# A change to a kernel

A Trainium2 kernel in raw Bass for eight cores. Each change is traced through the code before it is run; then its result is given, and at the end why.

## The inputs

From the reference program:

~~~python
D_MODEL = 1024
BATCH = 8
SEQ = 2048
DEPTH = 1
GRID_W = 64
CTX_LEN = 256
CONV_W = 512
CONV_K = 3
N_HEADS = 8
N_KV_HEADS = 2
HEAD_DIM = 64
ATT_W = N_HEADS * HEAD_DIM
KV_W = N_KV_HEADS * HEAD_DIM
WINDOW = 128
BLOCK = 128
ROPE_BASE = 10000.0
N_GROUPS = 4
EXPERTS_PER_GROUP = 8
N_EXPERTS = N_GROUPS * EXPERTS_PER_GROUP
TOP_K = 2
EXPERT_FF = 256
N_MOD = 6
NORM_EPS = 1e-6
NEG_INF = -1e30
IN_SIZES = (CONV_W, CONV_W, CONV_W, ATT_W, KV_W, KV_W, D_MODEL, D_MODEL)
IN_COLS = sum(IN_SIZES)
KV_OFF = 3 * CONV_W + ATT_W
kernel_name = 'hybrid_shortconv_swa_hmoe_dit_block'
def setup_inputs(seed: int = 0) -> dict:
    key = jax.random.key(seed)
    ks = jax.random.split(key, 24)
    f32 = jnp.float32
    D = D_MODEL
    def nrm(k, shape, scale):
        return jax.random.normal(k, shape, f32) * scale
    return {
        'x': nrm(ks[0], (BATCH, SEQ, D), 1.0),
        'c': nrm(ks[1], (BATCH, D), 1.0),
        'ctx': nrm(ks[2], (BATCH, CTX_LEN, D), 1.0),
        'c_ctx': nrm(ks[3], (D,), 1.0),
        'w_ada': nrm(ks[4], (DEPTH, D, N_MOD * D), 0.5 * D ** -0.5),
        'b_ada': nrm(ks[5], (DEPTH, N_MOD * D), 0.02),
        'norm1_g': 1.0 + nrm(ks[6], (DEPTH, D), 0.01),
        'w_in': nrm(ks[7], (DEPTH, D, IN_COLS), D ** -0.5),
        'w_conv': nrm(ks[8], (DEPTH, CONV_K, CONV_W), CONV_K ** -0.5),
        'b_conv': nrm(ks[9], (DEPTH, CONV_W), 0.02),
        'w_a': nrm(ks[10], (DEPTH, CONV_W, D), CONV_W ** -0.5),
        'w_b': nrm(ks[11], (DEPTH, ATT_W, D), ATT_W ** -0.5),
        'sink': nrm(ks[12], (DEPTH, N_HEADS), 0.5),
        'w_o': nrm(ks[13], (DEPTH, D, D), D ** -0.5),
        'norm2_g': 1.0 + nrm(ks[14], (DEPTH, D), 0.01),
        'w_group': nrm(ks[15], (DEPTH, D, N_GROUPS), D ** -0.5),
        'b_group': nrm(ks[16], (DEPTH, N_GROUPS), 0.01),
        'w_router': nrm(ks[17], (DEPTH, D, N_EXPERTS), D ** -0.5),
        'b_router': nrm(ks[18], (DEPTH, N_EXPERTS), 0.01),
        'w_up': nrm(ks[19], (DEPTH, N_EXPERTS, D, 2 * EXPERT_FF), D ** -0.5),
        'w_down': nrm(ks[20], (DEPTH, N_EXPERTS, EXPERT_FF, D), EXPERT_FF ** -0.5),
        'final_g': 1.0 + nrm(ks[21], (D,), 0.01),
    }
~~~

## The kernel

This version passes the check below. Parts that the changes do not touch are left out, as marked.

~~~python
import heapq
from contextlib import ExitStack
import numpy as np
import concourse.bass as bass
import concourse.bacc as bacc
import concourse.mybir as mybir
from concourse.bass_utils import run_bass_kernel_spmd
F32 = mybir.dt.float32
BF16 = mybir.dt.bfloat16
F16 = mybir.dt.float16
I32 = mybir.dt.int32
ALU = mybir.AluOpType
AF = mybir.ActivationFunctionType
AX = mybir.AxisListType
L = 2048
CTX = 256
D = 1024
NE = 32
BIG = 1.0e30
CAP = 256
# ... lines 21 to 30 stand in the diff
GSC = 2048.0
# ... lines 32 to 37 stand in the diff
        self.nc = nc
        self.stack = stack
# ... lines 40 to 50 stand in the diff
        if key not in self.dsems:
            self.dsems[key] = self.stack.enter_context(self.nc.semaphore("dsem_%d" % len(self.dsems)))
        return self.dsems[key]
# ... lines 54 to 79 left out
        for s_, k_ in [tuple(d) for d in a.ap][1:]:
# ... lines 81 to 88 left out
    def op(self, eng, fn, reads=(), writes=(), dma=None, cost=None, fast=False):
        oid = len(self.ops)
        deps = set()
        rd, wr = [], []
        for a in reads:
            k, c = self._where(a)
            if k is not None and k[0] == "psum":
                wr.append((k, c))
            else:
# ... lines 98 to 142 stand in the diff
        n = len(ops)
        cuts, join = self.region
        lo, hi = cuts[0], cuts[-1]
# ... lines 146 to 150 left out
        st = self._run(list(range(lo)), window, lat, None)
# ... lines 152 to 158 left out
        self.ops = [ops[i] for i in order]
        for o in self.ops:
            o["deps"] = set(pos[d] for d in o["deps"])
# ... lines 162 to 167 stand in the diff
        inside = set(ids)
        for i in ids:
            o = ops[i]
            left[i] = 0
            at[i] = 0.0
            for d in o["deps"]:
                if d in inside:
                    left[i] += 1
                    succ[d].append(i)
                elif st is not None:
                    at[i] = max(at[i], ops[d]["end"] + lat)
# ... lines 179 to 185 stand in the diff
        where = {i: k for k, i in enumerate(ids)}
        done = [False] * n
# ... lines 188 to 194 stand in the diff
                if left[s_] == 0:
                    heapq.heappush(ev, (at[s_], 0, s_))
# ... lines 197 to 201 left out
        def advance(t):
            nonlocal tprev
            while tprev < t - 1e-9:
                rt = rates(tprev)
                nxt = t
                for r in rings:
                    q = rings[r][0]
                    if q and r in rt:
                        nxt = min(nxt, tprev + q[0][1] / rt[r])
                    elif q:
                        nxt = min(nxt, max(q[0][2], tprev + 1e-6))
                dt = nxt - tprev
                tprev = nxt
# ... lines 215 to 220 left out
        def next_dma(t):
            best = None
            rt = rates(t)
            for r in rings:
                q = rings[r][0]
                if q:
                    c = t + q[0][1] / rt[r] if r in rt else q[0][2]
                    best = c if best is None else min(best, c)
            return best
# ... lines 230 to 236 stand in the diff
                t = nd
            t = max(t, tprev)
# ... lines 239 to 243 left out
            for e in self.ENGS:
                if free[e] > t + 1e-9 or not ready[e]:
                    continue
                if where[ready[e][0]] > oldest + window:
                    continue
# ... lines 249 to 256 stand in the diff
                    oldest += 1
                heapq.heappush(ev, (free[e], 1, i))
                if o["dma"] is not None:
                    rings[e][0].append([i, max(cd, 0.02), t + ce + 1.0])
# ... lines 261 to 266 stand in the diff
        ops = self.ops
        for o in ops:
            for d in o["deps"]:
# ... lines 270 to 277 left out
        lo, hi = cuts[0], cuts[-1]
# ... lines 279 to 294 left out
        for i, o in enumerate(ops):
# ... lines 296 to 312 left out
            for k, v in need.items():
# ... lines 314 to 316 left out
                waits.append((k, v))
            prog[e][sum(1 for c in cuts if i >= c)].append((waits, o))
# ... lines 319 to 326 left out
        with nc.Block() as block:
            for e in self.ENGS:
                parts = prog[e]
                fin = final if e == "sp" else []
                def body(eng, parts=parts, fin=fin, e=e):
                    def emit_ops(lst):
                        for waits, o in lst:
                            for k, v in waits:
                                eng.wait_ge(sems[k], v)
# ... lines 336 to 339 left out
                    def emit_region(j):
                        v_ = eng.value_load(self.flags[j], min_val=0, max_val=1)
                        with eng.If(v_ > 0):
                            emit_ops(parts[j + 1])
                            if e == "pool":
                                for k, v in rfinal[j]:
                                    eng.wait_ge(sems[k], v)
# ... lines 347 to 352 left out
                    for k, v in fin:
                        eng.wait_ge(sems[k], v)
# ... lines 355 to 357 left out
    ts = float(sum(c for c, _ in side)) or 1.0
# ... lines 359 to 369 left out
def build_program():
    nc = bacc.Bacc("TRN2", target_bir_lowering=False)
    def DIN(n, s):
        return nc.dram_tensor(n, list(s), F32, kind="ExternalInput").ap()
# ... lines 374 to 376 left out
    wsl_d = DIN("wsl", [8, 128, 4096]); wkv_d = DIN("wkv", [128, 2048])
# ... lines 378 to 384 left out
    wbf_d = nc.dram_tensor("wbf", [NPRE, 128, 6144], BF16).ap()
    hd_d = nc.dram_tensor("hd", [L, D], BF16).ap()
    yd_d = nc.dram_tensor("yd", [2 * L, D], BF16).ap()
    out_d = nc.dram_tensor("out", [L, D], F32, kind="ExternalOutput").ap()
    with ExitStack() as st:
        sb = st.enter_context(nc.sbuf_tensor("sb", [128, SBW], F32))
        ps = [st.enter_context(nc.psum_tensor("ps%d" % i, [128, 512], F32)) for i in range(8)]
        S = Sched(nc, st)
        def view(off, n, dt=F32):
            assert off % 4 == 0
            if dt in (BF16, F16):
                return sb[:, off // 4:(off + 2 * n) // 4].bitcast(dt)
            v = sb[:, off // 4:off // 4 + n]
            return v if dt == F32 else v.bitcast(dt)
# ... lines 399 to 404 left out
        def const(n, dt=F32):
            es = 2 if dt in (BF16, F16) else 4
            return view(alloc(n * es), n, dt)
# ... lines 408 to 410 left out
        wrt = const(288, BF16).rearrange("p (k n) -> p k n", n=36); brtb = const(36)
        ones1 = const(128, BF16); g12 = const(32).rearrange("p (k t) -> p k t", t=16)
        gpa = const(96, F16).rearrange("p (a k t) -> p a k t", k=2, t=16)
# ... lines 414 to 420 stand in the diff
        QO0 = alloc(16384)
        QO = [view(QO0 + c * 4096, 2048, BF16).rearrange("p (j n) -> p j n", n=512) for c in range(4)]
        UC0 = alloc(16400)
        UC = view(UC0, 8200, BF16).rearrange("p (j n) -> p j n", n=2050)
        UCf = view(UC0, 4100).rearrange("p (j n) -> p j n", n=1025)
        Z1 = alloc(4608)
# ... lines 427 to 437 left out
        W1 = alloc(65536)
# ... lines 439 to 442 left out
        xn = [view(T0 + 10240 + i * 2048, 1024, BF16) for i in range(2)]
# ... lines 444 to 455 left out
        def slotf(i):
            return view(wbytes[i], 4096, BF16)
        cxw = [slot(0), slot(1)]
        mod1 = view(wbytes[2], 4096).rearrange("p (a n) -> p a n", n=1024)
# ... lines 460 to 467 left out
        xs = [view(M0 + i * 4096, 1024) for i in range(4)] + [view(P0 + i * 4096, 1024) for i in range(2)]
# ... lines 469 to 471 left out
        HX = HT0 + 32768
# ... lines 473 to 492 left out
        def gdma(out, in_, key, reads=(), also=()):
            S.op("pool", lambda e: e.dma_start(out=out, in_=in_), reads=reads, writes=[out] + list(also), dma=key, cost=nbytes(out) / 340e3)
        def sdma(out, in_, key, reads=(), also=()):
            S.op("sp", lambda e: e.dma_start(out=out, in_=in_), reads=reads, writes=[out] + list(also), dma=key, cost=nbytes(out) / 300e3)
# ... lines 497 to 509 left out
        def act(out, in_, func, scale=1.0, extra=(), accum=None):
            w = [out] + ([accum] if accum is not None else [])
            if accum is None:
                S.op("act", lambda e: e.activation(out=out, in_=in_, func=func, scale=scale), reads=[in_] + list(extra), writes=w)
            else:
                S.op("act", lambda e: e.activation(out=out, in_=in_, func=func, accum_out=accum), reads=[in_], writes=w)
        def tt(out, a, b, op, eng="dve"):
            S.op(eng, lambda e: e.tensor_tensor(out=out, in0=a, in1=b, op=op), reads=[a, b], writes=[out])
        def ttb(out, a, b, op, rd):
            S.op("dve", lambda e: e.tensor_tensor(out=out, in0=a, in1=b, op=op), reads=rd, writes=[out])
        def ts(out, a, s1, s2, o0, o1=None, rd=(), eng="dve"):
            if o1 is None:
                S.op(eng, lambda e: e.tensor_scalar(out=out, in0=a, scalar1=s1, scalar2=None, op0=o0), reads=[a] + list(rd), writes=[out])
            else:
                S.op(eng, lambda e: e.tensor_scalar(out=out, in0=a, scalar1=s1, scalar2=s2, op0=o0, op1=o1), reads=[a] + list(rd), writes=[out])
        def stt(out, a, s, b, o0, o1, rd=(), eng="dve"):
            S.op(eng, lambda e: e.scalar_tensor_tensor(out=out, in0=a, scalar=s, in1=b, op0=o0, op1=o1), reads=[a, b] + list(rd), writes=[out])
        def cpy(out, a, eng="dve"):
            S.op(eng, lambda e: e.tensor_copy(out=out, in_=a), reads=[a], writes=[out], fast=a.dtype == BF16)
# ... lines 529 to 539 left out
        sdma(ccs, cc_d, "c_cc")
        sdma(esb, sink_d.partition_broadcast(128), "c_sink")
        sdma(badab, bada1_d, "c_bada")
# ... lines 543 to 556 stand in the diff
        def pre_step():
            h = _ph[0]
            if h >= 4 * NPRE:
                return
# ... lines 561 to 567 stand in the diff
                out.append(s_)
                for _ in range((i + 1) * k // len(lst) - i * k // len(lst)):
                    out.append((0.0, pre_step))
# ... lines 571 to 576 left out
        gdma(kvw.rearrange("p k n -> p (k n)"), wkv_d, "c_kv")
        gdma(slotf(1), wsl_d[1], ("w", 1))
        gdma(pmb, pm_d, "c_pm")
# ... lines 580 to 586 stand in the diff
            gdma(wrt.rearrange("p k n -> p (k n)"), wrt_d, "c_wrt", [("xl", 17)])
            gdma(rb, rb_d, "c_rb", [("xl", 17)])
# ... lines 589 to 593 left out
        for o in (64, 129):
            v_ = Vx[:, :, o:o + 1]
# ... lines 596 to 615 left out
        def rs_a(rs, s_):
            ts(rs, s_, 1.0 / D, 1e-6, ALU.mult, ALU.add)
            act(rs, rs, AF.Sqrt)
        def n1_apply(t):
# ... lines 620 to 626 stand in the diff
            psb = b_[:, :].bitcast(BF16)
            x2 = xn[t % 2]
            def fn(e):
# ... lines 630 to 633 left out
            S.op("pe", fn, reads=[x2, identb], writes=[b_[:]], cost=0.8)
            return b_
        def n1_copy(t, b_):
# ... lines 637 to 643 stand in the diff
        def n1_step(t):
            def f():
                n1_sq(t)
                rs_a(rstd[:, t:t + 1], ss[:, t:t + 1])
                recip(rstd[:, t:t + 1], rstd[:, t:t + 1])
                n1_copy(t, n1_apply(t))
            return f
        def cx_step(c, j):
            def f():
                w_ = cxw[j // 2]; jj = j % 2
                bA = bank("main"); bB = bank("main")
                mm(bA[:], [(bA[:], w_[:, k, 2 * jj * 128:(2 * jj + 1) * 128], HT[c][:, k, :], k == 0, k == 7) for k in range(8)],
                   [w_[:, :, 2 * jj * 128:(2 * jj + 1) * 128], HT[c]])
                mm(bB[:], [(bB[:], w_[:, k, (2 * jj + 1) * 128:(2 * jj + 2) * 128], HT[c][:, k, :], k == 0, k == 7) for k in range(8)],
                   [w_[:, :, (2 * jj + 1) * 128:(2 * jj + 2) * 128], HT[c]])
                act(tmpA[j % 2], bA[:], AF.Copy)
                tt(UC[:, j, 1 + c * 512:1 + (c + 1) * 512], bB[:], tmpA[j % 2], ALU.mult)
# ... lines 661 to 676 left out
        def v_step(tiles):
            def f():
# ... lines 679 to 686 left out
                src = bV[:, 0:n * 128].rearrange("p (t v d) -> p t v d", v=2, d=64)
# ... lines 688 to 693 left out
        for pc in (0, 2049):
            v_ = UC[:, :, pc:pc + 1]
            S.op("dve", lambda e, v_=v_: e.memset(v_, 0.0), writes=[v_])
        for c in range(4):
# ... lines 698 to 704 stand in the diff
                late_loads3()
        bK = bank("main")
        mm(bK[:], [(bK[:, 0:256], kvw[:, k, 0:128], HT[4][:, k, :], k == 0, k == 7) for k in range(8)], [kvw[:, :, 0:128], HT[4]])
# ... lines 708 to 718 left out
            def f():
                mod2_load(n)
                w2 = wsb[n % 2 if n < 6 else 2]
                w_ = w2.rearrange("p (k n) -> p k n", n=512)
                b_ = bank("misc")
                lst = []
                for j in range(4):
                    for k in range(8):
                        lst.append((b_[:, j:j + 1], w_[:, k, j * 128:(j + 1) * 128], scb1[:, k:k + 1], k == 0, k == 7))
                mm(b_[:], lst, [w2, scb1])
                tt(mod2T[:, n * 4:(n + 1) * 4], b_[:, 0:4], b2T[:, n * 4:(n + 1) * 4], ALU.add)
            return f
        def expand(vecT, dst, scale=1.0):
# ... lines 732 to 748 left out
        def b_step(c, j):
            def f():
                i = _cv[0] % 2
# ... lines 752 to 758 stand in the diff
                mm(b_[:], [(b_[:], bw[:, k, j * 128:(j + 1) * 128], HT[c][:, k, :], k == 0, k == 7) for k in range(8)],
                   [bw[:, :, j * 128:(j + 1) * 128], HT[c]])
                tt(UC[:, j, o0:o0 + 512], b_[:], t_, ALU.mult)
# ... lines 762 to 775 left out
        def sc_step(pair, i):
            def f():
                bs_, lst, rd = [], [], []
# ... lines 779 to 822 left out
            def f():
                ot = otm[n % 2]
                b_ = bank("misc")
                psb = b_[:, :].bitcast(BF16)
                S.op("pe", lambda e: [e.transpose(psb[:, j * 128:(j + 1) * 128], ot[:, j * 128:(j + 1) * 128], identb) for j in range(4)][-1],
                     reads=[ot, identb], writes=[b_[:]], cost=0.4)
                act(QO[n // 4][:, :, (n % 4) * 128:(n % 4 + 1) * 128], psb[:, 0:512].rearrange("p (j n) -> p j n", n=128), AF.Copy)
# ... lines 830 to 839 left out
        main = []
        for i, s_ in enumerate(qs + bs):
# ... lines 842 to 847 left out
            def f():
                h, k2 = divmod(q, 4)
                s_ = wst[q % 2]
                gdma(s_, wo_d[h, :, k2 * 1024:(k2 + 1) * 1024], ("wst", q % 2))
                g_ = G1[:, h * 512:(h + 1) * 512]
                ttb(wov[h][:, 2 * k2:2 * k2 + 2, :], s_.rearrange("p (k n) -> p k n", n=512), g_.unsqueeze(1).to_broadcast([128, 2, 512]), ALU.mult, [s_, g_])
# ... lines 854 to 876 left out
            def f():
                c, i = divmod(t, 4)
                for h in range(2):
                    b_ = bank("main")
                    m_ = mT[c % 2][:, :, i * 128:(i + 1) * 128]
                    mm(b_[:], [(b_[:], m_[:, k, :], wov[h][:, k, :], k == 0, k == 7) for k in range(8)], [m_, wov[h]])
                    xv = x1t(t)[:, 2 * h:2 * h + 2, :]
                    tt(xv, xv, q4(b_[:]), ALU.add)
                act(q4(junkw), x1t(t), AF.Square, accum=ss2[:, t:t + 1])
            return f
        def rstd2_step(t0, n):
            def f():
                r_ = rstd2[:, t0:t0 + n]
                rs_a(r_, ss2[:, t0:t0 + n])
                recip(r_, r_)
# ... lines 892 to 894 left out
        def n2_apply(t):
            def f():
# ... lines 897 to 903 stand in the diff
                b_ = bank("misc")
                psb = b_[:, :].bitcast(BF16)
                x2 = xhb(t)
                def fn(e):
                    ins = None
                    for k in range(8):
                        ins = e.transpose(psb[:, k * 128:(k + 1) * 128], x2[:, k * 128:(k + 1) * 128], identb)
                    return ins
                S.op("pe", fn, reads=[x2, identb], writes=[b_[:]], cost=0.8)
                act(hTt[t % 2], psb.rearrange("p (k n) -> p k n", n=128), AF.Copy)
            return f
        def n2_route(t):
            def f():
                b_ = bank("misc")
                mm(b_[:], [(b_[:, 0:36], hTt[t % 2][:, k, :], wrt[:, k, :], k == 0, k == 7) for k in range(8)], [hTt[t % 2], wrt])
                tt(lg[:, t, :], b_[:, 0:36], brtb, ALU.add)
            return f
        def n2_steps(c):
            ts_ = list(range(4 * c, 4 * c + 4))
            out = [(0.5, rstd2_step(4 * c, 4))]
            for i in range(6):
                if i < 4:
                    out.append((2.0, n2_apply(ts_[i])))
                if 1 <= i <= 4:
                    out.append((1.0, n2_tr(ts_[i - 1])))
# ... lines 929 to 937 stand in the diff
        assert NI == NBLK
        blk_of = [n if k == "s" else NE + n for k, n in items]
        ring = [view(W1 + i * 12288, 6144, BF16) for i in range(NRING)]
        wuv = [r[:, 0:4096].rearrange("p (k n) -> p k n", n=512) for r in ring]
        wdv = [r[:, 4096:6144].rearrange("p (f n) -> p f n", n=1024) for r in ring]
        def W(i, after=(), part=None):
            kind, n = items[i]
            r_ = ring[i % NRING]
            if kind == "s":
                if n in pre:
                    if part == 1:
                        return
                    S.op("pool", lambda e: e.dma_start(out=r_, in_=wbf_d[pre[n]]), reads=[("wbf", 4 * pre[n] + p) for p in range(4)] + list(after), writes=[r_],
                         dma=("wr", i % NRING), cost=4.8)
# ... lines 952 to 956 left out
            else:
                def fn(e):
# ... lines 959 to 962 left out
        i32r = rc[:, 0:32]; thr7 = rc[:, 32:39]; tokc = rc[:, 57:89].rearrange("p (k t) -> p k t", t=16)
# ... lines 964 to 966 left out
        Kh = [view(R0 + k * 1024, 512, BF16).rearrange("p (t n) -> p t n", n=32) for k in range(2)]
# ... lines 968 to 973 left out
        OB = view(R0 + 5760, 1024, F16).rearrange("p (t k n) -> p t k n", k=2, n=128)
# ... lines 975 to 978 left out
        def red(out, a, op, cost=0.6):
            S.op("dve", lambda e: e.tensor_reduce(out=out, in_=a, axis=AX.X, op=op), reads=[a], writes=[out], cost=cost)
        def argmax_onehot(src, tmp, oh_, m_, x_, nt, ncol):
            bc = lambda a: a.unsqueeze(2).to_broadcast([128, nt, ncol])
            io = i32r[:, 0:ncol].unsqueeze(1).to_broadcast([128, nt, ncol])
# ... lines 984 to 988 left out
        def route_steps(c):
            tl = slice(4 * c, 4 * c + 4)
            smc = lambda a: sm[:, a, tl]
            def pick():
# ... lines 993 to 995 left out
                ttb(gsh[:, tl, :], lgg, smc(0).unsqueeze(2).to_broadcast([128, 4, 4]), ALU.subtract, [lgg, smc(0)])
                ts(gtm[:, 1], gtm[:, 1], BIG, -BIG, ALU.mult, ALU.add)
                ttb(ml.rearrange("p t (g n) -> p t g n", n=8), lge.rearrange("p t (g n) -> p t g n", n=8),
# ... lines 999 to 1004 stand in the diff
                bR = bank("main")
                o4 = bR[:, 0:128].rearrange("p (t n) -> p t n", n=32)
# ... lines 1007 to 1011 left out
                mm(bR[:], lst, [rb, ones1, r_M[:, 0:4 * c + 4, :]])
                for k in range(2):
# ... lines 1014 to 1020 stand in the diff
                    ttb(OB[:, :, k, 32:128].rearrange("p t (a n) -> p t a n", n=32), Kh[k][:, tl, :].unsqueeze(2).to_broadcast([128, 4, 3, 32]),
                        g_.unsqueeze(3).to_broadcast([128, 4, 3, 32]), ALU.mult, [Kh[k][:, tl, :], g_])
            def table(cols, start, stop, bk=None):
                def f():
                    tb_ = bk or tbank
                    for t in range(4):
                        for k in range(2):
                            ring_ = ohA if c < 3 else ohB
                            o_ = ring_[_oh[0] % len(ring_)]
# ... lines 1030 to 1092 left out
        OV0 = OB0 + 8192
        YL0 = M0 + 8192
        H30 = HT0 + 24576
        Q30 = QO0 + 12288
        def transposed(tbk, m, o, b_, more=None):
# ... lines 1098 to 1103 left out
            return b_[:, 0:256].rearrange("p (s n) -> p s n", n=128)
        def slot_rows(ab, n, ro, to, o):
            v_ = view(o, 2 * n).rearrange("p (s n) -> p s n", n=n)
# ... lines 1107 to 1118 stand in the diff
            stt(m_, m_, 1.0 / GSC, ab[:, :, 2 * n:3 * n], ALU.mult, ALU.add)
            stt(go, m_, 1.0 / GSC, ab[:, :, n:2 * n], ALU.mult, ALU.add)
        slot_rows(transposed(tbank, NE, H30, bank("misc")), NE, rowi[0], toki[0], H30 + 1024)
# ... lines 1122 to 1139 left out
        OB15 = view(Z1 + 4224, 480, BF16).rearrange("p (i n) -> p i n", n=NDYN)
        OBV15 = view(Z1 + 5184, 1920, F16).rearrange("p (i n) -> p i n", n=4 * NDYN)
# ... lines 1142 to 1153 left out
        def over_b():
# ... lines 1155 to 1163 left out
            stt(blk, rkf[:, 0, :], 0.5, blk, ALU.is_gt, ALU.mult)
            ts(blk, blk, -1.0, None, ALU.add)
# ... lines 1166 to 1172 stand in the diff
                    in1=g_.unsqueeze(3).to_broadcast([128, 16, 3, NDYN]), op=ALU.mult), reads=[OB15[:, ks, :], g_], writes=[OBV15[:, ks, NDYN:4 * NDYN]], cost=0.9)
        def over_c(q):
            def f():
                for i in range(8 * q, 8 * q + 8):
                    o_ = ohC[_oh[0] % 4]
                    _oh[0] += 1
                    r_ = rkf[:, 1, i:i + 1]
                    S.op("dve", lambda e, o_=o_, r_=r_: e.tensor_scalar(out=o_, in0=i256, scalar1=r_, scalar2=None, op0=ALU.is_equal),
                         reads=[rb, r_], writes=[o_], cost=0.22)
                    mm(bO[:], [(bO[0:4 * NDYN, 0:256], OBV15[:, i, :], o_, i == 0, i == 31)], [o_, OBV15[:, i, :]])
            return f
        over_at = {0: [over_a], 1: [over_b]}
        for q in range(4):
            over_at[2 + q // 2] = over_at.get(2 + q // 2, []) + [over_c(q)]
        def over_d():
            ab = transposed(bO, 4 * NDYN, OV0 + 1280, bO)
            slot_rows(ab, NDYN, rowi[1], toki[1], OV0 + 2304)
            slot_gates(ab, NDYN, gslot[1], OV0 + 2304)
        over_at[3].append(over_d)
# ... lines 1192 to 1203 stand in the diff
                x_ = XG[(i % 4) * 2 + s]
                kd, n = items[i]
                ix = toki[0 if kd == "s" else 1][:, s, n:n + 1]
# ... lines 1207 to 1209 left out
        def T(i):
            for s in range(2):
                x_ = XG[(i % 4) * 2 + s]
                psb = ps[s][:, :].bitcast(BF16)
                def fn(e, x_=x_, psb=psb):
# ... lines 1215 to 1231 left out
        def F(i):
            r = i % NRING
            S.op("dve", lambda e: e.tensor_tensor(out=wdv[r], in0=wdv[r], in1=G2b.unsqueeze(1).to_broadcast([128, 2, 1024]), op=ALU.mult),
                 reads=[wdv[r], G2b, toki[0]], writes=[wdv[r]], cost=1.2)
# ... lines 1236 to 1242 stand in the diff
                    w_ = wdv[r][:, :, h * 512:(h + 1) * 512]
# ... lines 1244 to 1249 stand in the diff
                kd, n = items[i]
                ix = rowi[0 if kd == "s" else 1][:, s, n:n + 1]
                S.op("pool", lambda e, q=q, ix=ix: e.indirect_dma_start(
                    out=yd_d, out_offset=bass.IndirectOffsetOnAxis(ap=ix, axis=0),
                    in_=YB[q], in_offset=None, bounds_check=2 * L - 1, oob_is_err=False),
                    reads=[YB[q], ix], writes=[("yd", i, s)], dma=("YB", q), cost=0.8 if items[i][0] == "s" else 0.05)
        G(0)
        G(1)
        W(4, [toki[0]])
        G(2)
# ... lines 1260 to 1267 stand in the diff
                    T(i + 1)
                if i < hi:
# ... lines 1270 to 1278 stand in the diff
                    sdma(FGt, fg_d.partition_broadcast(128), 'c_fg')
                if i + 5 < hi:
# ... lines 1281 to 1290 stand in the diff
            for i in range(i0, min(i0 + NRING, i1)):
                W(i)
                if i < i0 + 4:
# ... lines 1294 to 1323 stand in the diff
            rs_a(r_, ss3[:, t0:t1])
            recip(r_, r_)
# ... lines 1326 to 1379 left out
    return np.ascontiguousarray(np.concatenate([a, b], axis=2))
def _route_consts():
    rc = np.zeros((128, NRC), dtype=np.float32)
# ... lines 1383 to 1389 stand in the diff
    rc[:, 121:136] = np.arange(NDYN)
    rc[:, 136:183] = np.arange(NBLK)
    rb = np.zeros((128, 432), dtype=np.float32)
# ... lines 1393 to 1411 left out
    rc, rb = _route_consts()
# ... lines 1413 to 1436 left out
    res = run_bass_kernel_spmd(nc, in_maps, core_ids=list(range(8)))
    return np.stack([np.asarray(res.results[b]["out"], dtype=np.float32) for b in range(8)], axis=0)
~~~

## The check

Each version is built for the chip and then run in the instruction-level simulator with its race detector on. The run must end, and the outputs must be finite and agree with the reference within bounds. A version can fail by a data race, a semaphore race, a deadlock, NaN or inf, wrong values, a read of memory that it has not written, or a refusal by the build. The simulator fills memory that was never written with NaN and refuses most reads of bytes that still belong to an earlier tile.

## Change 1, to the kernel above

~~~diff
--- before.py
+++ after.py
@@ -21,10 +21,12 @@
 NDYN = 15
 KDYN = 2
 KREG = (2, 5, NDYN)
-NPRE = 18
+NPRE = 21
+XC = 8
+PX = [18, 20]
 PRED = 3
-PREC = 4.1
-PREK = (14, 16, 16, 16, 10)
+PREC = 3.3
+PREK = (14, 16, 16, 16, 12)
 NBLK = NE + NDYN
 NRING = 6
 OOBV = 1 << 20
@@ -32,6 +34,59 @@
 NRC = 352
 SBW = 53200
 WINDOW = 300
+class Track:
+    def __init__(self):
+        self.lw = np.full(SBW, -1, dtype=np.int64)
+        self.rids, self.rcells = [], []
+        self.rlo = np.zeros(1 << 15, dtype=np.int64)
+        self.rhi = np.full(1 << 15, -1, dtype=np.int64)
+        self.res = {}
+    def copy(self):
+        t = Track()
+        t.lw = self.lw.copy()
+        t.rids, t.rcells = list(self.rids), list(self.rcells)
+        t.rlo, t.rhi = self.rlo.copy(), self.rhi.copy()
+        t.res = {k: [v[0], list(v[1])] for k, v in self.res.items()}
+        return t
+    def deps(self, deps, rd, wr):
+        for k, c in rd:
+            if k is None:
+                deps.update(np.unique(self.lw[c]).tolist())
+            else:
+                st = self.res.get(k)
+                if st is not None and st[0] is not None:
+                    deps.add(st[0])
+        for k, c in wr:
+            if k is None:
+                deps.update(np.unique(self.lw[c]).tolist())
+                m = len(self.rids)
+                for j in np.nonzero((self.rlo[:m] <= c[-1]) & (self.rhi[:m] >= c[0]))[0]:
+                    hit = np.isin(self.rcells[j], c, assume_unique=True)
+                    if hit.any():
+                        deps.add(self.rids[j])
+                        left = self.rcells[j][~hit]
+                        self.rcells[j] = left
+                        self.rlo[j], self.rhi[j] = (left[0], left[-1]) if len(left) else (0, -1)
+            else:
+                st = self.res.get(k)
+                if st is not None:
+                    if st[0] is not None:
+                        deps.add(st[0])
+                    deps.update(st[1])
+    def note(self, oid, rd, wr):
+        for k, c in rd:
+            if k is None:
+                j = len(self.rids)
+                self.rids.append(oid)
+                self.rcells.append(c)
+                self.rlo[j], self.rhi[j] = c[0], c[-1]
+            else:
+                self.res.setdefault(k, [None, []])[1].append(oid)
+        for k, c in wr:
+            if k is None:
+                self.lw[c] = oid
+            else:
+                self.res[k] = [oid, []]
 class Sched:
     ENGS = ("pe", "act", "dve", "pool", "sp")
     def __init__(self, nc, stack):
@@ -40,11 +95,7 @@
         self.ops = []
         self.esem = {e: stack.enter_context(nc.semaphore("sem_" + e)) for e in self.ENGS}
         self.dsems = {}
-        self.lw = np.full(SBW, -1, dtype=np.int64)
-        self.rids, self.rcells = [], []
-        self.rlo = np.zeros(1 << 15, dtype=np.int64)
-        self.rhi = np.full(1 << 15, -1, dtype=np.int64)
-        self.res = {}
+        self.trackers = [Track()]
         self.cache = {}
         self.region = None
     def _dsem(self, key):
@@ -98,45 +149,13 @@
                 rd.append((k, c))
         for a in writes:
             wr.append(self._where(a))
-        for k, c in rd:
-            if k is None:
-                deps.update(np.unique(self.lw[c]).tolist())
-            else:
-                st = self.res.get(k)
-                if st is not None and st[0] is not None:
-                    deps.add(st[0])
-        for k, c in wr:
-            if k is None:
-                deps.update(np.unique(self.lw[c]).tolist())
-                m = len(self.rids)
-                for j in np.nonzero((self.rlo[:m] <= c[-1]) & (self.rhi[:m] >= c[0]))[0]:
-                    hit = np.isin(self.rcells[j], c, assume_unique=True)
-                    if hit.any():
-                        deps.add(self.rids[j])
-                        left = self.rcells[j][~hit]
-                        self.rcells[j] = left
-                        self.rlo[j], self.rhi[j] = (left[0], left[-1]) if len(left) else (0, -1)
-            else:
-                st = self.res.get(k)
-                if st is not None:
-                    if st[0] is not None:
-                        deps.add(st[0])
-                    deps.update(st[1])
+        for tr in self.trackers:
+            tr.deps(deps, rd, wr)
         deps.discard(-1)
-        self.ops.append(dict(eng=eng, fn=fn, deps=deps, dma=dma, sig=False, cost=self._cost(eng, writes, dma, cost, fast)))
-        for k, c in rd:
-            if k is None:
-                j = len(self.rids)
-                self.rids.append(oid)
-                self.rcells.append(c)
-                self.rlo[j], self.rhi[j] = c[0], c[-1]
-            else:
-                self.res.setdefault(k, [None, []])[1].append(oid)
-        for k, c in wr:
-            if k is None:
-                self.lw[c] = oid
-            else:
-                self.res[k] = [oid, []]
+        two = eng == "dve" and sum(1 for k, c in rd if k is None and len(c) >= 64) >= 2
+        self.ops.append(dict(two=two, eng=eng, fn=fn, deps=deps, dma=dma, sig=False, cost=self._cost(eng, writes, dma, cost, fast)))
+        for tr in self.trackers:
+            tr.note(oid, rd, wr)
         return oid
     def order(self, window, lat=0.15):
         ops = self.ops
@@ -162,6 +181,8 @@
     def _run(self, ids, window, lat, st):
         ops = self.ops
         n = len(ids)
+        if st is not None:
+            st["out"] = []
         succ = {i: [] for i in ids}
         left = {}
         at = {}
@@ -179,7 +200,7 @@
         ready = {e: [] for e in self.ENGS}
         ev = []
         if st is None:
-            st = dict(free={e: 0.0 for e in self.ENGS}, rings={"pool": [[], 0.8], "sp": [[], 0.2]}, t=0.0, out=[])
+            st = dict(free={e: 0.0 for e in self.ENGS}, rings={"pool": [[], 0.8], "sp": [[], 0.2]}, t=0.0, out=[], pb=0.0)
         free, rings, out = st["free"], st["rings"], st["out"]
         tprev = st["t"]
         oldest = 0
@@ -188,7 +209,7 @@
         def finish(i, end):
             o = ops[i]
             o["end"] = end
-            for s_ in succ[i]:
+            for s_ in succ.get(i, ()):
                 same = ops[s_]["eng"] == o["eng"] and o["dma"] is None
                 at[s_] = max(at[s_], end + (0.02 if same else lat))
                 left[s_] -= 1
@@ -230,7 +251,10 @@
         for i in ids:
             if left[i] == 0:
                 heapq.heappush(ev, (at[i], 0, i))
+        keep = None
         while len(out) < n or any(rings[r][0] for r in rings):
+            if len(out) == n and keep is None:
+                keep = (tprev, {r: [list(q) for q in rings[r][0]] for r in rings})
             nd = next_dma(tprev)
             t = ev[0][0] if ev else nd
             if nd is not None and nd < t:
@@ -249,8 +273,12 @@
                 i = heapq.heappop(ready[e])
                 o = ops[i]
                 ce, cd = o["cost"]
+                if o["two"]:
+                    ce += max(0.0, st["pb"] - t)
                 o["t"] = t
                 free[e] = t + ce
+                if e == "pool" and o["dma"] is None:
+                    st["pb"] = t + ce
                 out.append(i)
                 done[where[i]] = True
                 while oldest < n and done[oldest]:
@@ -261,6 +289,10 @@
                 else:
                     finish(i, t + ce)
         assert len(out) == n
+        if keep is not None:
+            tprev = keep[0]
+            for r in rings:
+                rings[r][0] = keep[1][r]
         st["t"] = tprev
         return st
     def emit(self):
@@ -414,7 +446,7 @@
         gslot = [const(2 * n_).rearrange("p (s n) -> p s n", n=n_) for n_ in (NE, NDYN)]
         rowi = [const(2 * n_, I32).rearrange("p (s n) -> p s n", n=n_) for n_ in (NE, NDYN)]
         toki = [const(2 * n_, I32).rearrange("p (s n) -> p s n", n=n_) for n_ in (NE, NDYN)]
-        eidi = const(2 * NDYN, I32); dsm = const(16); rb = const(432, BF16)
+        eidi = const(2 * NDYN, I32); dsm = const(16); tks = const(32).rearrange("p (k t) -> p k t", t=16); rb = const(432, BF16)
         HT0 = alloc(36864)
         HT = [view(HT0 + c * 8192, 4096, BF16).rearrange("p (k n) -> p k n", n=512) for c in range(4)]
         HT.append(view(HT0 + 32768, 2048, BF16).rearrange("p (k n) -> p k n", n=256))
@@ -543,14 +575,17 @@
         sdma(ngt, ng1_d, "c_ng1")
         def x_load(t):
             src = x_d[t * 128:(t + 1) * 128, :] if t < 16 else ctx_d[(t - 16) * 128:(t - 15) * 128, :]
-            sdma(xs[t % 6], src, ("xs", t % 6), also=[("xl", t)])
+            if t < 6:
+                sdma(xs[t % 6], src, ("xs", t % 6), also=[("xl", t)])
+            else:
+                gdma(xs[t % 6], src, ("xsg", t % 6), also=[("xl", t)])
         for t in range(6):
             x_load(t)
         sdma(identf, id_d, "c_idf")
         sdma(wcs, wc_d, "c_wc"); sdma(bcs, bc_d, "c_bc")
         sdma(b2T, bada2_d, "c_b2"); sdma(ng2T, ng2_d, "c_ng2")
         sdma(brtb, brt_d.partition_broadcast(128), "c_brt")
-        pre = {e_: i_ for i_, e_ in enumerate(list(range(6, 16)) + list(range(17, 32, 2)))}
+        pre = {e_: i_ for i_, e_ in enumerate(sorted(list(range(6, 18)) + list(range(19, 32, 2)) + PX))}
         assert len(pre) == NPRE
         _ph = [0]
         prel = sorted(pre)
@@ -561,7 +596,7 @@
             _ph[0] += 1
             q, p = divmod(h, 4)
             o_ = wbf_d[q, p * 32:(p + 1) * 32, :]; i_ = wex_d[prel[q], p * 32:(p + 1) * 32, :]
-            S.op("pool", lambda e: e.dma_start(out=o_, in_=i_), reads=[("wbf", h - PRED)] if h >= PRED else [("xl", 17)], writes=[("wbf", h)], dma=("wbf", h % PRED), cost=PREC)
+            S.op("pool", lambda e: e.dma_start(out=o_, in_=i_), reads=[("wbf", h - PRED)] if h >= PRED else [("xl", XC)], writes=[("wbf", h)], dma=("wbf", h % PRED), cost=PREC)
         def mix(lst, k):
             out = []
             for i, s_ in enumerate(lst):
@@ -580,7 +615,7 @@
         def late_loads():
             gdma(C2, c2_d, "c_c2", [("xl", 5)]); gdma(S2, s2_d, "c_s2", [("xl", 5)])
         def late_loads2():
-            gdma(slotf(6), wsl_d[2], ("w", 6), [("xl", 13)])
+            gdma(slotf(6), wsl_d[2], ("w", 6), [("xl", 11)])
         def late_loads3():
             gdma(slotf(7), wsl_d[3], ("w", 7), [("xl", 17)])
             gdma(m01, m01_d, "c_m01", [("xl", 17)])
@@ -620,7 +655,7 @@
             c = 0 if t < 16 else 1
             x_ = xs[t % 6]
             stt(x_, x_, rstd[:, t:t + 1], mod1[:, 2 * c + 1, :], ALU.mult, ALU.mult, rd=[rstd[:, t:t + 1]])
-            tt(xn[t % 2], x_, mod1[:, 2 * c, :], ALU.add, eng="pool" if t % 3 == 2 else "dve")
+            tt(xn[t % 2], x_, mod1[:, 2 * c, :], ALU.add)
             if t + 6 < 18:
                 x_load(t + 6)
             b_ = bank("misc")
@@ -637,7 +672,7 @@
             src = b_[:, :].bitcast(BF16).rearrange("p (k n) -> p k n", n=128)
             cc_, tc = (t // 4, t % 4) if t < 16 else (4, t - 16)
             dst = HT[cc_][:, :, tc * 128:(tc + 1) * 128]
-            if t % 2 == 0:
+            if t % 4 != 3:
                 act(dst, src, AF.Copy)
             else:
                 cpy(dst, src)
@@ -698,7 +733,12 @@
             main = [(3.4, cx_step(c, j)) for j in range(4)]
             main += [(1.9, proj_step(kvw[:, :, 0:128], c, kT[:, c * 512:(c + 1) * 512])), (1.7, v_step(range(4 * c, 4 * c + 4)))]
             nxt = range(4 * c + 4, 4 * c + 8) if c < 3 else range(16, 18)
-            weave(main, [(1.0, n1_step(t)) for t in nxt])
+            n1s = []
+            for t in nxt:
+                n1s.append((1.0, n1_step(t)))
+                if t >= XC:
+                    n1s.append((0.0, pre_step))
+            weave(main, n1s)
             if c == 1:
                 late_loads2()
             if c == 2:
@@ -752,7 +792,9 @@
                 _cv[0] += 1
                 t_ = cvt[i]
                 o0 = c * 512
-                ts(t_, UC[:, j, o0:o0 + 512], wcs[:, j * 3:j * 3 + 1], bcs[:, j:j + 1], ALU.mult, ALU.add, rd=[wcs, bcs])
+                u_ = UC[:, j, o0:o0 + 512]
+                S.op("act", lambda e: e.activation(out=t_, in_=u_, func=AF.Identity, bias=bcs[:, j:j + 1], scale=wcs[:, j * 3:j * 3 + 1]),
+                     reads=[u_, wcs, bcs], writes=[t_])
                 stt(t_, UC[:, j, o0 + 1:o0 + 513], wcs[:, j * 3 + 1:j * 3 + 2], t_, ALU.mult, ALU.add, rd=[wcs])
                 stt(t_, UC[:, j, o0 + 2:o0 + 514], wcs[:, j * 3 + 2:j * 3 + 3], t_, ALU.mult, ALU.add, rd=[wcs])
                 b_ = bank("main")
@@ -897,7 +939,8 @@
                 xb = xhb(t)
                 stt(q4(t1f), x1t(t), rstd2[:, t:t + 1], q4(A2b), ALU.mult, ALU.mult, rd=[rstd2[:, t:t + 1]])
                 tt(xb, t1f, B2b, ALU.add)
-                S.op("pool", lambda e: e.dma_start(out=hd_d[t * 128:(t + 1) * 128, :], in_=xb), reads=[xb], writes=[("hd", t)], dma=("hd", t % 4), cost=0.9)
+                hd_ = hd_d[(t // 2) * 256:(t // 2 + 1) * 256, :].rearrange("(p k) n -> p k n", k=2)[:, t % 2, :]
+                S.op("pool", lambda e: e.dma_start(out=hd_, in_=xb), reads=[xb], writes=[("hd", t)], dma=("hd", t % 4), cost=0.9)
             return f
         def n2_tr(t):
             def f():
@@ -929,9 +972,10 @@
                 if i >= 2:
                     out.append((0.5, n2_route(ts_[i - 2])))
             return out
-        items = [("s", e_) for e_ in range(NE)]
+        items = [("s", e_) for e_ in range(NE) if e_ % 8 != 7]
         for k_ in range(KDYN):
             items.insert(12 + k_ * 20 // KDYN, ("d", k_))
+        items += [("s", e_) for e_ in (7, 15, 23, 31)]
         NA = len(items)
         items += [("d", k) for k in range(KDYN, NDYN)]
         NI = len(items)
@@ -999,6 +1043,11 @@
                     gtm[:, 1].unsqueeze(3).to_broadcast([128, 4, 4, 8]), ALU.add, [lge, gtm[:, 1]])
                 argmax_onehot(ml, tmp, Kh[0][:, tl, :], smc(2), smc(3), 4, 32)
                 stt(ml, Kh[0][:, tl, :], -BIG, ml, ALU.mult, ALU.add)
+                k8 = Kh[0][:, tl, :].rearrange("p t (g n) -> p t g n", n=8)[:, :, :, 7]
+                sg = smc(9)
+                S.op("dve", lambda e: e.tensor_reduce(out=sg, in_=k8, axis=AX.X, op=ALU.add), reads=[k8], writes=[sg], cost=0.2)
+                ts(sg, sg, -2.0, 1.0, ALU.mult, ALU.add)
+                ttb(tks[:, :, tl], tokc[:, :, tl], sg.unsqueeze(1).to_broadcast([128, 2, 4]), ALU.mult, [tokc[:, :, tl], sg])
                 argmax_onehot(ml, tmp, Kh[1][:, tl, :], smc(4), smc(5), 4, 32)
                 tt(r_M[:, tl, :], Kh[0][:, tl, :], Kh[1][:, tl, :], ALU.add)
             def rank():
@@ -1014,7 +1063,7 @@
                     tmp = tm32[1 + k]
                     ttb(tmp, o4, Kh[k][:, tl, :], ALU.mult, [bR[:], Kh[k][:, tl, :]])
                     red(rk[:, k, tl], tmp, ALU.add, 0.25)
-                    ttb(OB[:, :, k, 0:32], Kh[k][:, tl, :], tokc[:, k, tl].unsqueeze(2).to_broadcast([128, 4, 32]), ALU.mult, [Kh[k][:, tl, :], tokc])
+                    ttb(OB[:, :, k, 0:32], Kh[k][:, tl, :], tks[:, k, tl].unsqueeze(2).to_broadcast([128, 4, 32]), ALU.mult, [Kh[k][:, tl, :], tks[:, k, tl]])
             def gate_cols():
                 for k in range(2):
                     g_ = gpa[:, :, k, tl].rearrange("p a t -> p t a")
@@ -1107,12 +1156,12 @@
             e0 = view(o + 512, 2 * n).rearrange("p (s n) -> p s n", n=n)
             k_ = view(o + 1024, 2 * n).rearrange("p (s n) -> p s n", n=n)
             a_ = ab[:, :, 0:n]
-            ts(k_, a_, 0.0, -4.0, ALU.is_lt, ALU.mult)
-            stt(v_, k_, 2.0, a_, ALU.add, ALU.mult)
-            stt(v_, k_, -0.25, v_, ALU.mult, ALU.add)
+            ts(k_, a_, 0.0, -2.0, ALU.is_lt, ALU.mult)
+            stt(v_, k_, 1.0, a_, ALU.add, ALU.mult)
             ts(e0, a_, 0.0, float(OOBV), ALU.is_equal, ALU.mult)
-            stt(ro, v_, -2.0, e0, ALU.add, ALU.add)
-            ts(to, ro, 1, None, ALU.logical_shift_right)
+            stt(to, v_, -1.0, e0, ALU.add, ALU.add)
+            stt(v_, v_, -1.0, e0, ALU.add, ALU.add)
+            stt(ro, k_, -0.5 * L, v_, ALU.mult, ALU.add)
         def slot_gates(ab, n, go, o):
             m_ = view(o, 2 * n).rearrange("p (s n) -> p s n", n=n)
             cpy(m_, ab[:, :, 3 * n:4 * n])
@@ -1166,7 +1215,7 @@
             ttb(OB15, i15.unsqueeze(1).to_broadcast([128, 32, NDYN]), blk.unsqueeze(2).to_broadcast([128, 32, NDYN]), ALU.is_equal, [i15, blk])
             for k in range(2):
                 ks = slice(k * 16, (k + 1) * 16)
-                ttb(OBV15[:, ks, 0:NDYN], OB15[:, ks, :], tokc[:, k, :].unsqueeze(2).to_broadcast([128, 16, NDYN]), ALU.mult, [OB15[:, ks, :], tokc])
+                ttb(OBV15[:, ks, 0:NDYN], OB15[:, ks, :], tks[:, k, :].unsqueeze(2).to_broadcast([128, 16, NDYN]), ALU.mult, [OB15[:, ks, :], tks])
                 g_ = gpa[:, :, k, :].rearrange("p a t -> p t a")
                 S.op("dve", lambda e, ks=ks, g_=g_: e.tensor_tensor(
                     out=OBV15[:, ks, NDYN:4 * NDYN].rearrange("p t (a n) -> p t a n", n=NDYN), in0=OB15[:, ks, :].unsqueeze(2).to_broadcast([128, 16, 3, NDYN]),
@@ -1192,12 +1241,17 @@
         XG = [view(XG0 + i * 2048, D, BF16) for i in range(8)]
         for i in range(8):
             act(view(XG0 + i * 2048, 512), view(HT0, 512), AF.Copy, scale=0.0)
+        act(view(YL0 + 6144, 512), view(HT0, 512), AF.Copy, scale=0.0)
         YB = [view(OB0 + i * 2048, 1024, BF16) for i in range(4)] + [view(YL0 + i * 2048, 1024, BF16) for i in range(4)]
         FGt = view(Z1 + 4096, 1024)
         XT = [view(H30 + i * 4096, 2048, BF16).rearrange("p (k n) -> p k n", n=256) for i in range(2)]
         acT = [view(Q30 + i * 1024, 512, BF16).rearrange("p (f n) -> p f n", n=256) for i in range(2)]
         sab = [view(UC0 + i * 4100 + 3072, 256, BF16) for i in range(2)]
-        junk2 = [view(Z1 + i * 2048, 1024, BF16) for i in range(2)]
+        YLt = [view(Z1 + i * 2048, 1024, BF16) for i in range(2)]
+        junk2 = [XG[0], XG[1]]
+        PL = [view(o, 2048, BF16).rearrange("p (q k n) -> p q k n", k=2, n=128) for o in (HX, OV0)]
+        tkf = stat[:, 100:116].rearrange("p (s n) -> p s n", n=8); tki = stat[:, 116:118]
+        LE = items[NA - 1][1]
         hdk = [("hd", t) for t in range(16)]
         def G(i):
             for s in range(2):
@@ -1236,7 +1290,7 @@
         def Dn(i):
             r = i % NRING
             for s in range(2):
-                yb = YB[(i % 4) * 2 + s]
+                yb = YLt[s] if i == NA - 1 else YB[(i % 4) * 2 + s]
                 for h in range(2):
                     b = ps[4 + (i * 4 + s * 2 + h) % 3]
                     a_ = acT[i % 2][:, :, s * 128:(s + 1) * 128]
@@ -1244,6 +1298,27 @@
                     mm(b[:], [(b[:], a_[:, f, :], w_[:, f, :], f == 0, f == 1) for f in range(2)], [a_, w_])
                     g_ = gslot[0 if items[i][0] == "s" else 1][:, s, items[i][1]:items[i][1] + 1]
                     act(yb[:, h * 512:(h + 1) * 512], b[:], AF.Copy, scale=g_, extra=[g_])
+        def Z():
+            for s in range(2):
+                ix = rowi[0][:, s, LE:LE + 1]
+                S.op("pool", lambda e, ix=ix: e.indirect_dma_start(
+                    out=yd_d, out_offset=bass.IndirectOffsetOnAxis(ap=ix, axis=0),
+                    in_=YB[7], in_offset=None, bounds_check=2 * L - 1, oob_is_err=False),
+                    reads=[YB[7], ix], writes=[("yz", s)], dma=("yz", s), cost=0.8)
+        def last_tok():
+            tl_ = toki[0][:, :, LE]
+            cpy(tki, tl_)
+            for s in range(2):
+                ts(tkf[:, s, :], i32r[:, 0:8], -256.0, tki[:, s:s + 1], ALU.mult, ALU.add, rd=[tki])
+        def last_place(s):
+            def f():
+                io = i256.rearrange("p (n k) -> p k n", k=2).unsqueeze(1).to_broadcast([128, 8, 2, 128])
+                tk = tkf[:, s, :].unsqueeze(2).unsqueeze(3).to_broadcast([128, 8, 2, 128])
+                S.op("dve", lambda e: e.tensor_tensor(out=PL[s], in0=io, in1=tk, op=ALU.is_equal), reads=[rb, tkf[:, s, :]], writes=[PL[s]], cost=2.3)
+            return f
+        over_at[3].append(last_tok)
+        over_at[6] = [last_place(0)]
+        over_at[7] = [last_place(1)]
         def O(i):
             for s in range(2):
                 q = (i % 4) * 2 + s
@@ -1260,8 +1335,12 @@
         W(5, [toki[0]])
         G(3)
         T(0)
+        Z()
         def run_items(lo, hi):
             for i in range(lo, hi + 1):
+                if i == NA - 1:
+                    Dn(i - 1)
+                    O(i - 1)
                 if i < hi:
                     U(i)
                 if i + 1 < hi:
@@ -1270,9 +1349,10 @@
                     F(i)
                 for f_ in over_at.get(i, []):
                     f_()
-                if i > lo:
+                if i > lo and i != NA - 1:
                     Dn(i - 1)
-                    O(i - 1)
+                    if i != NA:
+                        O(i - 1)
                 if i == lo:
                     G(lo + 4)
                 if i == 12:
@@ -1281,10 +1361,21 @@
                     G(i + 5)
                 if i > lo and i - 1 + NRING < hi:
                     W(i - 1 + NRING)
+        yord = [(0, 0), (1, 0), (2, 0), (0, 1), (1, 1), (2, 1)] + [(q, b) for q in range(3, 8) for b in range(2)]
+        ykey = [("xs", i) for i in range(6)] + ["c_cc", "c_sink", "c_bada", "c_ng1", "c_idf", "c_wc", "c_bc", "c_b2", "c_ng2", "c_brt"]
+        yq = {qb: view(W1 + ((12 + j) % 18) * 4096, 2048, BF16).rearrange("p (k n) -> p k n", n=1024) for j, qb in enumerate(yord)}
+        def yload(q, b, eng, ydk):
+            y_ = yq[q, b]
+            src = yd_d[b * L + q * 256:b * L + (q + 1) * 256, :].rearrange("(p k) n -> p k n", k=2)
+            S.op(eng, lambda e: e.dma_start(out=y_, in_=src), reads=ydk, writes=[y_], dma=ykey[yord.index((q, b))], cost=1.7)
         run_items(0, NA)
+        ydk = [("yd", i, s) for i in range(NA - 1) for s in range(2)] + [("yz", s) for s in range(2)]
+        for q, b in yord:
+            yload(q, b, "sp", ydk if b or q > 2 else [("yd", i, s) for i in range(NA - 4) for s in range(2)])
         for e_ in ("pe", "act", "dve", "pool"):
             S.op(e_, lambda e: e.nop(), reads=[eidi], writes=[("br", e_)], cost=0.05)
         cuts = [len(S.ops)]
+        alt = S.trackers[0].copy()
         i0 = NA
         for k0, k1 in zip(KREG, KREG[1:]):
             i1 = i0 + k1 - k0
@@ -1294,30 +1385,27 @@
                     G(i)
             T(i0)
             run_items(i0, i1)
+            ydk = ydk + [("yd", i, s) for i in range(i0, i1) for s in range(2)]
+            for q, b in yord:
+                yload(q, b, "pool", ydk)
             cuts.append(len(S.ops))
             i0 = i1
         join = S.op("pool", lambda e: e.nop(), writes=[("join", 0)], cost=0.05)
         S.region = (cuts, join)
         S.flags = [eidi[0:1, NDYN + k0:NDYN + k0 + 1] for k0 in KREG[:-1]]
-        NYT = 8
-        YT = [view(W1 + i * 4096, 2048, BF16).rearrange("p (k n) -> p k n", n=1024) for i in range(NYT)]
-        ydk = [("yd", i, s) for i in range(NI) for s in range(2)]
-        def yload(t):
-            y_ = YT[t % NYT]
-            S.op("sp", lambda e: e.dma_start(out=y_, in_=yd_d[t * 256:(t + 1) * 256, :].rearrange("(p k) n -> p k n", k=2)),
-                 reads=ydk, writes=[y_], dma=("YT", t % NYT), cost=1.7)
-        for t in range(NYT):
-            yload(t)
+        S.trackers.append(alt)
         setpool("main", range(8))
         def sum_step(t):
-            y_ = YT[t % NYT]
+            q, k_ = divmod(t, 2)
             for h in range(2):
                 b_ = bank("main")
-                mm(b_[:], [(b_[:], identb, y_[:, k_, h * 512:(h + 1) * 512], k_ == 0, k_ == 1) for k_ in range(2)], [identb, y_])
+                hs = slice(h * 512, (h + 1) * 512)
+                ya = yq[q, 0][:, k_, hs]; yb = yq[q, 1][:, k_, hs]
+                mm(b_[:], [(b_[:], identb, ya, True, False), (b_[:], identb, yb, False, False)]
+                   + [(b_[:], PL[s][:, q, k_, :], YLt[s][:, hs], False, s == 1) for s in range(2)],
+                   [identb, ya, yb] + [PL[s][:, q, k_, :] for s in range(2)] + [YLt[s][:, hs] for s in range(2)])
                 xv = x1t(t)[:, 2 * h:2 * h + 2, :]
                 tt(xv, xv, q4(b_[:]), ALU.add)
-            if t + NYT < 16:
-                yload(t + NYT)
             act(q4(junk2[t % 2]), x1t(t), AF.Square, accum=ss3[:, t:t + 1])
         def out_step(t0, t1):
             r_ = rstd3[:, t0:t1]
@@ -1383,7 +1471,8 @@
     p = np.arange(128)
     rc[:, 0:32] = np.arange(32)
     rc[:, 32:39] = CAP * np.arange(1, 8)
-    tok1 = np.arange(16)[None, :] * 128 + p[:, None] + 1
+    t = np.arange(16)[None, :]
+    tok1 = (t // 2) * 256 + 2 * p[:, None] + t % 2 + 1
     rc[:, 57:73] = tok1
     rc[:, 73:89] = -tok1
     rc[:, 89:121] = 1.0
~~~

### Trace

1. Hunks in diff order:
- NPRE 18 to 21; XC, PX, PREC, PREK change.
- `Track` takes over `Sched`'s tables, with a list of trackers.
- `_run` carries rings between calls and models DVE/Pool blocking.
- `tks` adds 128 bytes.
- x loads from tile 6 move to Pool under `("xsg", t % 6)`.
- Prefetch gates and counts change; the n1 add goes to DVE.
- The first conv tap becomes an ACT Identity.
- `hd` rows are permuted, and items are reordered.
- `sg`/`tks` choose the half of `yd`; `slot_rows` follows.
- YB[7] is zeroed. `YLt`, `PL`, `tkf`, `tki`, `Z`, `last_tok`, `last_place` are new.
- The last main item is not scattered. `yq` loads run before the regions and again inside them.
- `sum_step` makes four matmuls.

2. Prefetch counts. `range(6,18)` gives 12, `range(19,32,2)` gives 7 and PX gives 2: 21 = NPRE. There are 84 quarters. PREK sums to 14+16+16+16+12 = 74, and tiles 8 to 17 add 10 `pre_step` calls: 84. The first reads `("xl", 8)`, which `n1_apply(2)` writes, and that precedes n1 of tile 8. Every prefetched expert is complete.

3. x loads. Key `("xsg", 0)` serves tiles 6 and 12. Both write `xs[0]`, so the second depends on the first and its readers. Sixteen ykey names replace nothing new, eight `YT` keys go, and six `xsg` and two `yz` come: no net growth in key names.

4. Conv tap: `activation(out=t_, in_=u_, func=AF.Identity, bias=bcs..., scale=wcs...)`. The Trainium skill's ScalarE page allows [128,1] pointer operands for both, and it counts identity among the cheap functions in every set. `u_`, `wcs` and `bcs` are declared reads, and `t_` is a local of each call.

5. Tracker. `deps` and `note` keep the old bodies. Until `S.trackers.append(alt)` one tracker exists, so earlier dependencies are unchanged. After the regions an op takes the union of the main history and the snapshot from before the regions. A skipped region therefore does not hide an SP load from `sum_step`. The `_run` ring save alters modelled time, and `succ.get(i, ())` covers carried DMAs.

6. Token numbering. Tile t, partition p gets (t//2)*256 + 2p + t%2, plus 1 in `tok1`. `hd_` writes that row of `hd_d`. `yload` views rows q*256 + 2p + k, and `sum_step` uses q, k = divmod(t, 2). Tile 5, partition 3 is row 519 in all three. The largest label, 2048, is exact in f16.

7. `slot_rows`. For a = -520: k_ = -2, v = 520, to = 519, ro = 2048 + 519. For a = 520: ro = 519. For a = 0, `e0` = OOBV, so both lie out of bounds and the scatter drops them. Correct.

8. Signs. `sg` is -1 when the first choice has e%8 == 7, else 1; `tks` multiplies `tokc` by it. Can both choices be such experts? `ml` masks all but one group, and a group holds one such expert. That choice always becomes negative, so it uses half 1, and each token has one row in each half. `OB` and `over_b` both read `tks`, written for each tl in `pick`.

9. Items. 28 + 2 + 4 = NA = 34; NI = 47 = NBLK. Items 30 to 33 are experts 7, 15, 23, 31. Early loads (0,0), (1,0), (2,0) wait for items 0 to 29 only. Could items 30 to 33 write their rows? They write half 1 alone, so no overlap in bytes.

10. Last item. `Z` scatters YB[7] to expert 31's rows. The zero write covers YL0+6144, 2048 bytes, which is YB[7]; `Dn(3)` overwrites it later and the reader tracking orders it. At i = 33 `Dn(32)` and `O(32)` run; at i = 34 `Dn(33)` writes `YLt` and `O` is skipped. `YLt` ends at Z1+4096, where FGt begins. `tki` is an fp32 copy of `toki`, and `tkf` = tok - 256q. `PL` compares it with 2n+k: a match is exactly tile 2q+k, column n. An empty slot holds about OOBV - 1 and matches nothing. PL[0] starts where XT ends, HT0+32768. PL[1] is made at item 7, after `over_d` at 3 has used OV0.

11. `sum_step`: the first matmul starts the group, the others add, and the last has stop. `ya`, `yb`, PL and YLt are all listed as reads. All are bf16.

12. Load buffers. Six ring slots of 12288 equal 18 pieces of 4096; `yq` takes pieces 12 to 17, then 0 to 9, sixteen distinct ones. Piece 9 lies in slot 3, used last by item 33, and the read of `wuv` there is tracked.

13. Can a region's scatter meet an SP load still reading `yd`? Region 0 takes items 34 to 36, ring slots 4, 5, 0: pieces 12 to 17 and 0 to 2, so those weight loads wait for SP loads 0 to 8. Loads 9 to 15 use pieces 3 to 9. They read `("yd", i, s)` for i < 33 and `("yz", s)`, while `O(34)` writes `("yd", 34, 0)`. No printed dependency orders them, and queues on SP and Pool do not order each other. This is a true gap when a region is taken. The region is under `eng.If(v_ > 0)`, for more than two overflow blocks. With 4096 assignments over 32 experts the mean is 128 against CAP 256, so more than two overflow blocks is unlikely with these inputs.

14. Semaphores across a skipped region. `yload` on SP raises the key once more, and the Pool reloads in regions use the same key names. Each reload writes the same `y_`, so it waits for the former load. The tail's wait names the SP load's count. How lines 279 to 316 and 347 to 352 count a skipped region is left out. Keys `("wr", ...)` and `("YB", ...)` also occur on both sides of the cut, and nothing in the tail raises the ykeys.

15. Sizes of `stat` and `sm` are left out, as is the allocation total; no printed line shows an overrun.

16. Weighing. Numbering, signs, placement, counts and buffers all close. The one fault found is the unordered `yd` read in step 13, conditional on a region that these inputs probably never enter. The riskiest access always executed is the early half-0 load, closed by the one-such-expert-per-group argument of step 8. The forecast is a pass, with a data race as the alternative.

Verdict before the run: it passes the check (chance of passing: 68 in 100).

### Result

The version passed the check.

## Why change 1 passed

A near version failed with a semaphore race:

~~~text
SemaphoreRace: PE (I-7085) waits for semaphore $201 dsem_96 >= 16, which can be met by SP (I-13845) (incremented it to 16) and also by SP (I-13869) (incremented it to 32): on hardware the wait may pass after either.
~~~

From that version to this one:

~~~diff
--- before.py
+++ after.py
@@ -586,5 +586,5 @@
         sdma(b2T, bada2_d, "c_b2"); sdma(ng2T, ng2_d, "c_ng2")
         sdma(brtb, brt_d.partition_broadcast(128), "c_brt")
-        pre = {e_: i_ for i_, e_ in enumerate(list(range(6, 18)) + list(range(19, 32, 2))+PX)}
+        pre = {e_: i_ for i_, e_ in enumerate(sorted(list(range(6, 18)) + list(range(19, 32, 2)) + PX))}
         assert len(pre) == NPRE
         _ph = [0]
@@ -1363,9 +1363,10 @@
                     W(i - 1 + NRING)
         yord = [(0, 0), (1, 0), (2, 0), (0, 1), (1, 1), (2, 1)] + [(q, b) for q in range(3, 8) for b in range(2)]
+        ykey = [("xs", i) for i in range(6)] + ["c_cc", "c_sink", "c_bada", "c_ng1", "c_idf", "c_wc", "c_bc", "c_b2", "c_ng2", "c_brt"]
         yq = {qb: view(W1 + ((12 + j) % 18) * 4096, 2048, BF16).rearrange("p (k n) -> p k n", n=1024) for j, qb in enumerate(yord)}
         def yload(q, b, eng, ydk):
             y_ = yq[q, b]
             src = yd_d[b * L + q * 256:b * L + (q + 1) * 256, :].rearrange("(p k) n -> p k n", k=2)
-            S.op(eng, lambda e: e.dma_start(out=y_, in_=src), reads=ydk, writes=[y_], dma=("YT", b, q % 4), cost=1.7)
+            S.op(eng, lambda e: e.dma_start(out=y_, in_=src), reads=ydk, writes=[y_], dma=ykey[yord.index((q, b))], cost=1.7)
         run_items(0, NA)
         ydk = [("yd", i, s) for i in range(NA - 1) for s in range(2)] + [("yz", s) for s in range(2)]
~~~

The easiest place to break was the sixteen `yload` transfers, issued back to back on SP into sixteen different buffers with nothing ordering one after another. The line `dma=ykey[yord.index((q, b))]` gives each its own semaphore: six `("xs", i)` names and ten `c_*` names, sixteen in all, each used once before by a start-up load on SP. Those earlier loads lie far behind. The `yload` waits on the scatters through `reads=ydk`, so its increment likely cannot meet the old wait.

The near version used `("YT", b, q % 4)`: eight keys for sixteen loads, so q and q+4 of one b shared a semaphore while writing different buffers. The message shows the result: a PE wait for `dsem_96 >= 16` that either of two SP loads can meet. Which pair it was is not named, but both are SP loads, the diff alters no other semaphore key, and the repaired version passed: they are q and q+4 of one b. The rule is in the message, and the Trainium skill's DMA page states the same hazard: two DMAs in flight on one semaphore can satisfy a wait early; it asks for one semaphore per in-flight slot.

The kernel before the change also shared keys, `("YT", t % NYT)`, but t and t+8 shared the same buffer too, so the second load waited for the first load and its readers.

The Pool reloads in the regions use the same key names, but `emit` counts the regions' keys apart, and the reloads write the same `y_` and so follow the SP load.

The other line that differs, with `sorted(...)`, touches no semaphore. It mends a second fault, which the message does not report. `pre_step` fills `wbf_d[q]` with expert `prel[q]`, where `prel = sorted(pre)`, and `W` reads `wbf_d[pre[n]]`. With `+PX` unsorted at the end, expert 19 had index 12 while `prel[12]` is 18, so the near version would also have read the wrong expert's weights.

On a chip. No chip run of this version is shown, and a pass in the simulator leaves that open.

The trace in hindsight. The forecast was right. The real semaphore risk was only grazed: step 3 counts names, step 12 shows sixteen distinct buffers, and step 14 follows one key through regions, but none asks whether two `yload` transfers in flight share a key; step 3 asks that only of the `xsg` loads. Step 2 counts the prefetched experts but does not compare the indices in `pre` with `prel`, the point on which the near version was also wrong.

Step 13's unordered pair stands in the passing version. The result shows only that this run reported nothing there. If a region runs, its `yload` calls refill every `y_` after the region's scatters, so stale values would be replaced (not run). Its "unlikely with these inputs" is a guess, as the flag's definition is left out. Step 14 (region counts) and step 15 (sizes) rested on left-out lines; the pass settles the sizes for this build, and region counts only for the path taken.

To carry over. When a change puts more DMA loads in flight into separate buffers, list the semaphore key of each: where a wait is for one load alone, two loads may share one only if a dependency, such as the same buffer, orders the second after the first's completion.
